# Layer stack: windowed attention, convolutional gated FFNs and a state-space layer

A Trainium2 kernel in Tile, and a series of changes to it. Each change is traced through the code, then its result is given.

Activations are held as eight slices of 128 features by up to 384 tokens, in three token blocks of 384, 384 and 320. `rstd` squares the slices on the scalar engine, sums them into `acc` on the vector engine, reduces across partitions with matmuls against `self.ones` (1/D), takes an inverse square root by Newton steps on the vector engine, and spreads the result over partitions with transposes into `pr`. `pre_norm` returns high and low halves of the scaled input together with `r`, and writes `rb`; `attention` multiplies its query, key and value projections by `rb` or by `r` after the matmuls. Weights stream through the `raw` and `big` slots in the order of `wsrc`, and products accumulate in five `mm` PSUM slots. Tracked reads and writes of each tile give the ordering between engines, and a tile waits for a free slot of its tag before its first write.

## The inputs

The reference program's inputs, by name, type and shape:

~~~text
x_prompt: float32 [1, 1024, 1024]
x_sample: float32 [1, 64, 1024]
cache_k: float32 [1, 1, 128, 4, 64]
cache_v: float32 [1, 1, 128, 4, 64]
state_ssm_re: float32 [1, 1, 64, 64]
state_ssm_im: float32 [1, 1, 64, 64]
cache_conv: float32 [2, 1, 2, 5632]
g_pre_mix: float32 [2, 1024]
g_post_mix: float32 [2, 1024]
g_pre_ffn: float32 [2, 1024]
g_post_ffn: float32 [2, 1024]
w_qkv: float32 [1, 1024, 1536]
b_qkv: float32 [1, 1536]
attn_sinks: float32 [1, 16]
w_o: float32 [1, 1024, 1024]
b_o: float32 [1, 1024]
ssm_lam_re: float32 [1, 64, 64]
ssm_lam_im: float32 [1, 64, 64]
ssm_log_dt: float32 [1, 64]
ssm_b_re: float32 [1, 64, 64, 16]
ssm_b_im: float32 [1, 64, 64, 16]
ssm_c_re: float32 [1, 64, 16, 64]
ssm_c_im: float32 [1, 64, 16, 64]
ssm_d: float32 [1, 1024]
w_glu: float32 [1, 1024, 2048]
b_glu: float32 [1, 2048]
w_up: float32 [2, 1024, 5632]
conv_w: float32 [2, 3, 5632]
conv_b: float32 [2, 5632]
w_down: float32 [2, 2816, 1024]
~~~

## The kernel

This version passes the check below. Parts that the changes do not touch are left out, as marked.

~~~python
import math
from contextlib import ExitStack, contextmanager
import concourse.bass as bass
import concourse.tile as tile
from concourse import mybir
from concourse._compat import with_exitstack
F32 = mybir.dt.float32
F32R = mybir.dt.float32r
I32 = mybir.dt.int32
AF = mybir.ActivationFunctionType
ALU = mybir.AluOpType
AX = mybir.AxisListType
P = 128
D = 1024
KD = 8
SEQ, DEC, PAST = 1024, 64, 512
T = SEQ + DEC
BLK = [(0, 384), (384, 384), (768, 320)]
DFF = 2816
KF = DFF // P
MAGIC = 0x5F3759DF
AHEAD = 2
LOW = 1500
HIGH = 0
NC_ = 137
OBC, OCC, OTB = 128, 320, 576
PRM = 852
class Core:
    def __init__(self, ctx, tc, a):
        self.ctx, self.tc, self.nc, self.a = ctx, tc, tc.nc, a
        nc = self.nc
        pool = lambda n, **k: ctx.enter_context(tc.tile_pool(name=n, bufs=1, **k))
        self.ready, self.wsrc = [], [("w_qk", 8), ("w_qk", 9), ("w_v", 0), ("w_v", 1)] + [("w_qk", m) for m in range(KD)]
        self.wsrc += [("w_o", m) for m in range(KD)]
        for i in range(2):
            for c in range(KF // 2 + 1):
                if c < KF // 2:
                    self.wsrc += [("w_up", i, m + e) for m in (2 * c, 2 * c + 1) for e in (0, KF)]
                if c > 0:
                    self.wsrc += [("w_down", i, 2 * c - 2 + e) for e in range(2)]
            if i == 0:
                self.wsrc += [("w_glu", m + e) for m in range(KD) for e in (0, KD)]
        self.const = pool("const")
        self.wts = pool("wts")
        self.blk = pool("blk")
        self.yp = pool("yp")
        self.tmp = pool("tmp")
        self.small = pool("small")
        self.ps = pool("ps", space=bass.MemoryType.PSUM)
        self.dram = pool("dr", space=bass.MemoryType.DRAM)
        jp = self.col_minus_row()
        self.ident = self.const.tile([P, P], F32, name="ident")
        nc.vector.tensor_scalar(self.ident, jp, 0.0, None, op0=ALU.is_equal)
        self.ones = self.const.tile([P, 1], F32, name="ones")
        nc.vector.memset(self.ones, 1.0 / D)
        pp = a["pp"]
        self.pp = self.const.tile([P, pp.shape[1]], F32, name="ppt")
        nc.gpsimd.dma_start(self.pp, pp)
        self.nsnk = self.const.tile([P, 8], F32, name="nsnk")
        nc.vector.tensor_scalar(self.nsnk, self.pp[:, PPO["snk"]:PPO["snk"] + 8], -1.0, None, op0=ALU.mult)
    def col_minus_row(self):
        jp = self.t4([P, P], "jp", I32)
        self.nc.gpsimd.iota(jp, pattern=[[1, P]], base=0, channel_multiplier=-1)
        return jp
    def bt(self, pool, b, name, dt=F32):
        n = BLK[b][1]
        if b < 2:
            return pool.tile([P, KD, n], dt, name=name, tag=pool.name + "A", bufs=4 if pool is self.blk else 2)
        return pool.tile([P, KD, n], dt, name=name, tag=pool.name + "B", bufs=2 if pool is self.blk else 1)
    def t4(self, shape, name, dt=F32):
        return self.tmp.tile(shape, dt, name=name, tag="t4", bufs=5)
    def big(self, shape, name, dt=F32R):
        return self.wts.tile(shape, dt, name=name, tag="big", bufs=6)
    @contextmanager
    def later(self, n):
        p = self.tc.cur_priority
        self.tc.cur_priority = p + n
        yield
        self.tc.cur_priority = p
    @contextmanager
    def boundary(self):
        with self.tc.tile_pool(name="bd", bufs=1) as self.bd:
            yield
    def n2(self, n, name):
        return self.bd.tile([P, 2, n], F32, name=name, bufs=2)
    def pt(self, shape, name):
        return self.prep.tile(shape, F32, name=name, tag="pt", bufs=2)
    def mm_ps(self, name="mm"):
        return self.ps.tile([P, 512], F32, name=name, tag="mm", bufs=5)
    def sm_ps(self, name="sm"):
        return self.ps.tile([P, 512], F32, name=name, tag="sm", bufs=2)
    @staticmethod
    def staged(units, lag=1):
        live = []
        for u in units + [None] * 8:
            if u is not None:
                live.append(u)
            for v in list(reversed(live)):
                if next(v, StopIteration) is StopIteration:
                    live.remove(v)
    @staticmethod
    def tail_order(n, k):
        return [(m, b) for m in range(n - k) for b in range(3)] + [(m, b) for b in range(3) for m in range(n - k, n)]
    def unit(self, src):
        while len(self.wsrc) and len(self.ready) < 1 + AHEAD:
            x = self.wsrc.pop(0)
            self.ready.append((x, self.load_unit(x)))
        x, w = self.ready.pop(0)
        assert x is src or x == src, "order of use"
        return w
    def load_unit(self, src):
        nc = self.nc
        ap = self.a[src[0]]
        for i in src[1:]:
            ap = ap[i]
        raw = self.wts.tile([P, D], F32, name="raw", bufs=2)
        nc.sync.dma_start(raw, ap)
        w = self.big([P, 2, D], "whl")
        nc.scalar.activation(w[:, 0], raw, AF.Copy)
        nc.vector.tensor_sub(w[:, 1], raw, w[:, 0].bitcast(F32))
        return w
    def mm3(self, out, w, sl, xh, xl, start, stop):
        nc = self.nc
        nc.tensor.matmul(out, w[:, 0, sl], xl, start=start, stop=False)
        nc.tensor.matmul(out, w[:, 0, sl], xh, start=False, stop=False)
        nc.tensor.matmul(out, w[:, 1, sl], xh, start=False, stop=stop)
    def rstd(self, src, n, tag, extra=False, bcast=True):
        nc = self.nc
        acc = self.n2(n, tag)
        nc.scalar.activation(acc, src[:, 0:2], AF.Square)
        for q in range(1, 4):
            sq = self.n2(n, tag)
            nc.scalar.activation(sq, src[:, 2 * q:2 * q + 2], AF.Square)
            nc.vector.tensor_add(acc, acc, sq)
        p0 = self.tc.cur_priority
        self.tc.cur_priority = p0 - HIGH
        cuts = [(c, min(c + P, n)) for c in range(0, n, P)] + ([(n - P, n)] if extra else [])
        pr = self.ps.tile([P, 512], F32, name="pr", tag="sp", bufs=1) if tag == "sqa" else self.sm_ps("pr")
        st = pr[:, 384:]
        for i, (c, e) in enumerate(cuts):
            for h in range(2):
                nc.tensor.matmul(st[:e - c, i:i + 1], acc[:, h, c:e], self.ones, start=h == 0, stop=h == 1)
        nt = len(cuts)
        v = self.small.tile([P, 4, 4], F32, name="nv", bufs=2)
        x, hx, r, t = (v[:, i, :nt] for i in range(4))
        if n % P:
            nc.vector.memset(v, 1.0)
            k = n // P
            nc.vector.tensor_scalar(x[:, :k], st[:, :k], 1e-6, None, op0=ALU.add)
            nc.vector.tensor_scalar(x[:n % P, k:k + 1], st[:n % P, k:k + 1], 1e-6, None, op0=ALU.add)
            if extra:
                nc.vector.tensor_scalar(x[:, k + 1:], st[:, k + 1:nt], 1e-6, None, op0=ALU.add)
        else:
            nc.vector.tensor_scalar(x, st[:, :nt], 1e-6, None, op0=ALU.add)
        ri = r.bitcast(I32)
        nc.vector.tensor_scalar(ri, x.bitcast(I32), 1, None, op0=ALU.logical_shift_right)
        nc.vector.tensor_scalar(hx, x, -0.5, None, op0=ALU.mult)
        nc.vector.tensor_scalar(ri, ri, -1.0, float(MAGIC), op0=ALU.mult, op1=ALU.add)
        for _ in range(3):
            nc.vector.tensor_mul(t, r, r)
            nc.vector.tensor_mul(t, t, hx)
            nc.vector.scalar_tensor_tensor(r, t, 1.5, r, op0=ALU.add, op1=ALU.mult)
        for i, (c, e) in enumerate(cuts[:(n + P - 1) // P] if bcast else []):
            w = e - c
            nc.tensor.transpose(pr[:, c:e], r[:w, i:i + 1].to_broadcast([w, P]), self.ident[:w, :w])
        self.tc.cur_priority = p0
        return pr, r
    def pre_norm(self, xt, b, g, rb, extra=False):
        nc = self.nc
        t0, n = BLK[b]
        hh, hl = self.bt(self.blk, b, "hh", F32R), self.bt(self.blk, b, "hl", F32R)
        for k in range(KD):
            gk = g[:, k:k + 1]
            nc.scalar.activation(hh[:, k], xt[:, k], AF.Copy, scale=gk)
            nc.vector.scalar_tensor_tensor(hl[:, k], xt[:, k], gk, hh[:, k].bitcast(F32), op0=ALU.mult, op1=ALU.subtract)
        pr, r = self.rstd(xt, n, "sqb", extra)
        nc.scalar.activation(rb[:, t0:t0 + n], pr[:, :n], AF.Copy)
        return hh, hl, r
    def post_norm(self, y, b, g, xsrc):
        nc = self.nc
        n = BLK[b][1]
        pr, _ = self.rstd(y, n, "sqa")
        for q in range(4):
            xl = self.n2(n, "xl")
            nc.sync.dma_start(xl, xsrc[:, 2 * q:2 * q + 2])
            for k in range(2 * q, 2 * q + 2):
                nc.vector.scalar_tensor_tensor(y[:, k], y[:, k], g[:, k:k + 1], pr[:, :n], op0=ALU.mult, op1=ALU.mult)
            (nc.gpsimd if q % 2 or b < 2 else nc.vector).tensor_add(y[:, 2 * q:2 * q + 2], y[:, 2 * q:2 * q + 2], xl)
    def ffn(self, i, h, rb, after, side=None):
        nc, tc, a = self.nc, self.tc, self.a
        off = PPO
        cw = lambda j, m: self.pp[:, off["cw"] + (i * 3 + j) * 44 + m:off["cw"] + (i * 3 + j) * 44 + m + 1]
        cb = lambda m: self.pp[:, off["cb"] + i * 44 + m:off["cb"] + i * 44 + m + 1]
        y = [None] * 3
        cst = self.small.tile([P, 44, 2, 2], F32, name="cst", bufs=1)
        def up_start(m):
            w = self.unit(("w_up", i, m))
            u = self.t4([P, T + 4], "u")
            nc.vector.memset(u[:, 0:2], 0.0)
            c0 = off["cc"] + (i * 44 + m) * 2
            nc.vector.tensor_copy(u[:, SEQ + 2:SEQ + 4], self.pp[:, c0:c0 + 2])
            return w, u
        def up_block(w, u, b):
            t0, n = BLK[b]
            ps = self.mm_ps()
            for k in range(KD):
                self.mm3(ps[:, :n], w, slice(k * P, (k + 1) * P), h[b][0][:, k], h[b][1][:, k], k == 0, k == KD - 1)
            np_ = min(n, SEQ - t0)
            nc.vector.tensor_mul(u[:, t0 + 2:t0 + 2 + np_], rb[:, t0:t0 + np_], ps[:, :np_])
            if np_ < n:
                nc.vector.tensor_mul(u[:, SEQ + 4:], rb[:, SEQ:], ps[:, np_:n])
        def up_tile(m):
            if m in first:
                w, u = first.pop(m)
            else:
                w, u = up_start(m)
                for b in range(3):
                    up_block(w, u, b)
            nc.vector.tensor_copy(cst[:, m], bass.AP(tensor=u.tensor, offset=u[:, SEQ:SEQ + 2].offset,
                                                     ap=[u.ap[0], [T + 2 - SEQ, 2], [1, 2]]))
            t = self.t4([P, T + 2], "t")
            nc.scalar.activation(t, u[:, 0:T + 2], AF.Identity, bias=cb(m), scale=cw(0, m))
            nc.vector.scalar_tensor_tensor(t, u[:, 1:T + 3], cw(1, m), t, op0=ALU.mult, op1=ALU.add)
            nc.vector.scalar_tensor_tensor(t, u[:, 2:T + 4], cw(2, m), t, op0=ALU.mult, op1=ALU.add)
            return t
        def g_tile(f):
            ta = up_tile(f)
            nc.scalar.activation(ta, ta, AF.Gelu_apprx_tanh)
            tb = up_tile(KF + f)
            nc.vector.tensor_mul(ta[:, :SEQ], ta[:, :SEQ], tb[:, :SEQ])
            nc.vector.tensor_mul(ta[:, SEQ + 2:], ta[:, SEQ + 2:], tb[:, SEQ + 2:])
            gp = self.big([P, 2, T], "g")
            for s, d, n in ((0, 0, SEQ), (SEQ + 2, SEQ, DEC)):
                nc.scalar.activation(gp[:, 0, d:d + n], ta[:, s:s + n], AF.Copy)
                nc.vector.tensor_sub(gp[:, 1, d:d + n], ta[:, s:s + n], gp[:, 0, d:d + n].bitcast(F32))
            return gp
        def down(c, gs, last):
            ws = [self.unit(("w_down", i, 2 * c + k)) for k in range(2)]
            def part(b):
                t0, n = BLK[b]
                if c == 0:
                    y[b] = self.bt(self.yp, b, "y")
                for m in range(KD):
                    ps = self.mm_ps()
                    for k in range(2):
                        self.mm3(ps[:, :n], ws[k], slice(m * P, (m + 1) * P), gs[k][:, 0, t0:t0 + n], gs[k][:, 1, t0:t0 + n],
                                 k == 0, k == 1)
                    if c == 0:
                        nc.scalar.activation(y[b][:, m], ps[:, :n], AF.Copy)
                    else:
                        nc.vector.tensor_add(y[b][:, m], y[b][:, m], ps[:, :n])
                if last:
                    after(b, y[b])
            for b in range(3):
                part(b)
        first = {m: up_start(m) for m in (0, KF, 1)}
        for b in range(3):
            for w, u in first.values():
                up_block(w, u, b)
        prev = None
        for c in range(KF // 2):
            gs = []
            f_ = 2 * c
            for k in range(2):
                gs.append(g_tile(2 * c + k))
                for _ in range(1 if f_ + k < 3 else 2):
                    if side is not None:
                        with self.later(LOW):
                            next(side, None)
            if prev is not None:
                down(c - 1, prev, False)
            prev = gs
        nc.gpsimd.dma_start(a["o_conv"][i], cst.rearrange("p m s j -> p (m s j)"))
        if side is not None:
            for _ in side:
                pass
            self.hd = []
            self.pms = [self.ssm_pm(q) for q in range(6)]
        with self.boundary():
            down(KF // 2 - 1, prev, True)
    def attention(self, h, rb, after):
        nc, tc, a = self.nc, self.tc, self.a
        off = PPO
        with tc.tile_pool(name="at", bufs=1) as ap:
            kT = ap.tile([P, 2, T + P], F32, name="kT")
            vt = ap.tile([P, 10, 2 * P], F32, name="vt")
            cs = self.big([P, 2, T], "cs", F32)
            bv = self.t4([P, 2 * P], "bv")
            nc.gpsimd.dma_start(cs, a["rope"])
            nc.gpsimd.dma_start(bv, a["b_v"].to_broadcast([P, 2 * P]))
            nc.gpsimd.dma_start(kT[:, :, T:], a["cache_k"])
            nc.gpsimd.dma_start(vt[:, 9], a["cache_v"])
            swap = [i + 8 if i < 8 else i - 8 if i < 16 else i for i in range(32)]
            q = [None] * 3
            def rope_tile(m, dst):
                w = self.unit(("w_qk", m))
                for b, (t0, n) in enumerate(BLK):
                    ps = self.mm_ps()
                    for k in range(KD):
                        self.mm3(ps[:, :n], w, slice(k * P, (k + 1) * P), h[b][0][:, k], h[b][1][:, k], k == 0, k == KD - 1)
                    x = self.t4([P, 2, n], "rx")
                    bc = off["bqkv"] + m
                    nc.vector.tensor_mul(x[:, 0], rb[:, t0:t0 + n], ps[:, :n])
                    nc.scalar.activation(x[:, 0], x[:, 0], AF.Identity, bias=self.pp[:, bc:bc + 1])
                    nc.vector.stream_shuffle(x[:, 1], x[:, 0], swap)
                    nc.gpsimd.tensor_mul(x[:, 1], x[:, 1], cs[:, 1, t0:t0 + n])
                    nc.vector.tensor_mul(x[:, 0], x[:, 0], cs[:, 0, t0:t0 + n])
                    nc.vector.tensor_add(dst(b), x[:, 0], x[:, 1])
            for p in range(2):
                rope_tile(8 + p, lambda b: kT[:, p, BLK[b][0]:BLK[b][0] + BLK[b][1]])
            wv = [self.unit(("w_v", i)) for i in range(2)]
            for tt in range(9):
                b = min(tt // 3, 2)
                o = tt * P - BLK[b][0] if tt < 8 else BLK[2][1] - P
                ps = self.mm_ps()
                for k in range(KD):
                    w, s = wv[k // 4], slice((k % 4) * 256, (k % 4) * 256 + 256)
                    hh, hl = h[b][0][:, k, o:o + P], h[b][1][:, k, o:o + P]
                    nc.tensor.matmul(ps[:, :256], hl, w[:, 0, s], start=k == 0, stop=False)
                    nc.tensor.matmul(ps[:, :256], hh, w[:, 0, s], start=False, stop=False)
                    nc.tensor.matmul(ps[:, :256], hh, w[:, 1, s], start=False, stop=k == KD - 1)
                i = tt - 3 * b if tt < 8 else 3
                nc.vector.scalar_tensor_tensor(vt[:, tt], ps[:, :256], h[b][2][:, i:i + 1], bv, op0=ALU.mult, op1=ALU.add)
            for p in range(2):
                nc.gpsimd.dma_start(a["o_kp"][:, p], kT[:, p, SEQ - P:SEQ])
                nc.gpsimd.dma_start(a["o_ks"][:, p, :64], kT[:, p, T + 64:])
                nc.gpsimd.dma_start(a["o_ks"][:, p, 64:], kT[:, p, SEQ:T])
            nc.gpsimd.dma_start(a["o_vp"], vt[:, 7])
            nc.gpsimd.dma_start(a["o_vs"][:64], vt[64:, 9])
            nc.gpsimd.dma_start(a["o_vs"][64:], vt[64:, 8])
            for b in range(3):
                q[b] = self.bt(self.yp, b, "q")
            for m in range(8):
                rope_tile(m, lambda b: q[b][:, m])
            oh = [None] * 3
            def scores(c, p):
                b = min(c // 6, 2)
                t0 = c * 64 - BLK[b][0]
                odd = c == 16 or c % 2 == 1
                nk = 64 * min(c + 1, 3) if c < 16 else 192
                k0 = max(c - 2, 0) * 64 if c < 16 else SEQ
                if c == 16:
                    tiles = [8, 9]
                elif odd:
                    tiles = [(c - 3) // 2, (c - 1) // 2]
                else:
                    tiles = [(c - 2) // 2, c // 2]
                first = 1 if c < 2 else 0
                qb = self.t4([P, 4, 2, 64], "qb")
                nc.gpsimd.memset(qb[:64, :, 1], 0.0)
                nc.gpsimd.memset(qb[64:, :, 0], 0.0)
                nc.vector.tensor_copy(qb[:64, :, 0], q[b][:64, p * 4:p * 4 + 4, t0:t0 + 64])
                nc.vector.tensor_copy(qb[64:, :, 1], q[b][64:, p * 4:p * 4 + 4, t0:t0 + 64])
                bg = self.big([P, 2, D], "ptT", F32)
                pt = bg[:, 0].rearrange("q (j e k) -> q j e k", j=4, e=4)
                tT = bg[:, 1].rearrange("k (i c) -> k i c", i=2)
                if odd:
                    if c != 1:
                        nc.gpsimd.memset(pt[:, :, 0], 0.0)
                    e0 = 4 - nk // 64
                else:
                    nc.gpsimd.memset(pt[:, :, 3], 0.0)
                    e0 = 3 - nk // 64
                s4 = self.small.tile([P, 5, 4], F32, name="s4", bufs=3)
                mx, nm, sm, es, rr = (s4[:, i] for i in range(5))
                sps = []
                for jj in range(2):
                    ps = self.mm_ps("sps")[:, :2 * nk].rearrange("q (j k) -> q j k", j=2)
                    for j in range(2):
                        nc.tensor.matmul(ps[:, j], qb[:, 2 * jj + j].rearrange("d a q -> d (a q)"), kT[:, p, k0:k0 + nk],
                                         start=True, stop=True)
                    nc.vector.tensor_reduce(mx[:, 2 * jj:2 * jj + 2], ps, axis=AX.X, op=ALU.max)
                    sps.append(ps)
                snk = self.pp[:, off["snk"] + p * 4:off["snk"] + p * 4 + 4]
                nc.vector.scalar_tensor_tensor(nm, mx, -0.125, self.nsnk[:, p * 4:p * 4 + 4], op0=ALU.mult, op1=ALU.min)
                nc.vector.tensor_add(es, snk, nm)
                for j in range(4):
                    nc.scalar.activation(pt[:, j, e0:e0 + nk // 64].rearrange("q e k -> q (e k)"), sps[j // 2][:, j % 2], AF.Exp,
                                         bias=nm[:, j:j + 1], scale=0.125, accum_out=sm[:, j:j + 1])
                nc.scalar.activation(es, es, AF.Exp)
                yield
                nc.vector.tensor_add(sm, sm, es)
                nc.vector.reciprocal(rr, sm)
                pv = pt[:, :, e0:e0 + nk // 64].rearrange("q j e k -> q j (e k)")
                nc.vector.tensor_mul(pv, pv, rr[:, :, None].to_broadcast([P, 4, nk]))
                for i in range(first, 2):
                    ps = self.mm_ps("tps")
                    for j in range(4):
                        nc.tensor.transpose(ps[:, j * P:(j + 1) * P], pt[:, j, 2 * i:2 * i + 2].rearrange("q e k -> q (e k)"),
                                            self.ident)
                    if i == 0:
# ... lines 392 to 396 left out
                for e in range(2):
                    for i in range(first, 2):
                        nc.tensor.matmul(po[64 * e:64 * e + 64, :256],
                                         vt[:, tiles[i], (2 * p + e) * 64:(2 * p + e) * 64 + 64],
                                         tT[:, i].rearrange("k (j a q) -> k a j q", j=4, a=2)[:, e], start=i == first, stop=i == 1)
# ... lines 402 to 424 left out
    def ssm_setup(self):
        nc, a = self.nc, self.a
        NG = 64
        self.prm = self.dram.tile([P, NG, PRM], F32, name="prm")
        self.kd = self.dram.tile([NG * 32, 15, 16], F32, name="kd")
        self.sd = self.dram.tile([P, NG, 2, 16], F32, name="sd")
        self.cf = self.const.tile([P, 5, NG], F32, name="cf")
        self.sg = self.const.tile([P, 2], F32, name="sg")
        nc.vector.memset(self.sg[:64, 0:1], -1.0)
        nc.vector.memset(self.sg[64:, 0:1], 1.0)
        nc.vector.memset(self.sg[:64, 1:2], 1.0)
        nc.vector.memset(self.sg[64:, 1:2], -1.0)
    def ssm_small(self):
        nc, a = self.nc, self.a
        V = nc.vector
        NG = 64
        ta = self.prep.tile([P, 4, 2, 138], F32, name="tab").rearrange("p a b c -> p (a b c)")[:, :12 * NG].rearrange("p (a g) -> p a g", a=12)
        tb = self.prep.tile([P, 4, P], F32, name="t2").rearrange("p a b -> p (a b)")[:, :4 * NG].rearrange("p (a g) -> p a g", a=4)
# ... lines 443 to 447 left out
        MUL, ADD, SUB = ALU.mult, ALU.add, ALU.subtract
        def exp(out, x):
            big = 12582912.0 + 127.0
            ts(T1, x, 1.4426950408889634, MUL, big, ADD)
            ts(T2, T1, big, SUB)
            V.scalar_tensor_tensor(T3, T2, -0.693145751953125, x, op0=MUL, op1=ADD)
            V.scalar_tensor_tensor(T3, T2, -1.42860677e-6, T3, op0=MUL, op1=ADD)
            V.tensor_scalar(T1.bitcast(I32), T1.bitcast(I32), 23, None, op0=ALU.logical_shift_left)
            ts(T2, T3, 1.0 / 40320, MUL)
            for k in range(7, 0, -1):
                V.scalar_tensor_tensor(T2, T2, 1.0 / math.factorial(k), T3, op0=ADD, op1=MUL)
            V.scalar_tensor_tensor(out, T2, 1.0, T1, op0=ADD, op1=MUL)
# ... lines 460 to 528 left out
    def ssm_chunk(self, q):
        nc, a = self.nc, self.a
        G, V = nc.gpsimd, nc.vector
# ... lines 532 to 538 left out
        bc = self.prep.tile([P, 4, 160], F32, name="bc", bufs=1)
        pw = self.prep.tile([P, 4, 2, 16], F32, name="pw")
# ... lines 541 to 546 left out
        t2 = self.prep.tile([P, 4, P], F32, name="t2")
# ... lines 548 to 569 left out
        for e in range(4):
            r = slice(32 * e, 32 * e + 32)
            nc.tensor.matmul(kps[r, 0:16], bb[:, e], ca[:, e], start=True, stop=True)
            nc.tensor.matmul(kps[r, 16:P], bb[:, e], v4(pp[:, :, 0])[:, e].rearrange("p i t -> p t i")[:, 0:7], start=True, stop=True)
        kt = self.prep.tile([P, P + 16], F32, name="kt")
        dm = kt[:, P:]
# ... lines 576 to 589 left out
        for e in range(4):
            nc.tensor.transpose(wps[:, e * P:e * P + P], w[:, e], self.ident)
        b3 = self.pt([P, 4, 192], "b3")
        wv = wps.rearrange("p (g n) -> p g n", g=4)
# ... lines 594 to 596 left out
        tab = self.prep.tile([P, 4, 2, 138], F32, name="tab")
# ... lines 598 to 614 left out
    def ssm_toeplitz(self, q):
        nc = self.nc
        tl, tp = self.pt([P, 8, P], "tl"), self.pt([P, 8, P], "tp")
        kd = self.kd
        for s in range(8):
            src = bass.AP(tensor=kd.tensor, offset=kd[8 * q * 32:8 * q * 32 + 1, 7 - s].offset, ap=[[240, 16], [7680, 8], [1, P]])
            dst = tl.rearrange("(j s) g f -> j s g f", s=8)[:, s]
            nc.sync.dma_start(dst, src)
        nc.scalar.activation(tp.rearrange("p g (i t) -> p g i t", i=16), tl.rearrange("p g (t i) -> p g i t", i=16), AF.Copy)
        nc.sync.dma_start(self.prm[:, 8 * q:8 * q + 8, 0:P], tp)
    def ssm_prep(self):
        self.prep_ctx = self.tc.tile_pool(name="prep", bufs=1)
# ... lines 627 to 637 left out
    def ssm_norm(self, xt, b, g):
# ... lines 639 to 642 left out
        hd = self.dram.tile([D, 8, nb], F32, name=f"hd{b}")
# ... lines 644 to 669 left out
        for i in range(nt):
            w = min(P, n - i * P)
            nc.vector.tensor_scalar(ex[:w, 16 * i:16 * i + w // 8], self.dsel[:w, :w // 8], r[:w, i:i + 1], None, op0=ALU.mult)
            nc.tensor.matmul(ps[:, 16 * i:16 * i + w // 8], self.lsel[:w], ex[:w, 16 * i:16 * i + w // 8], start=True, stop=True)
        if b < 2:
            nc.scalar.activation(self.rs[:, 48 * b:48 * b + 48], ps[:, :48], AF.Copy)
# ... lines 676 to 678 left out
    def ssm_load(self, b):
# ... lines 680 to 682 left out
        for i, ng in enumerate((22, 22, 18, 2)):
            if b == 0:
                if i < 3:
                    u = self.yp.tile([P, ng, NC_], F32, name="U", tag="ypA" if i < 2 else "ypB", bufs=2 if i < 2 else 1)
                else:
                    u = self.sp.tile([P, ng, NC_], F32, name="U3")
# ... lines 689 to 691 left out
            o += ng
            (nc.vector if b == 2 or i % 2 else nc.gpsimd).tensor_mul(u, u, self.rs[:, None, c0:c0 + nb].to_broadcast([P, ng, nb]))
    def ssm_pm(self, q):
        tag, n = (("blkA", 4) if q % 3 < 2 else ("blkB", 2)) if q < 6 else ("big", 6)
        pool = self.blk if q < 6 else self.wts
        pm = pool.tile([P, 2, PRM], F32, name="pm", tag=tag, bufs=n)
        self.nc.sync.dma_start(pm, self.prm[:, 2 * q:2 * q + 2])
        return pm
    def ssm(self, after):
        nc, tc, a = self.nc, self.tc, self.a
        off = PPO
        yd = self.dram.tile([D, 8, NC_], F32, name="yd")
        zh, zl = [None] * 3, [None] * 3
        with tc.tile_pool(name="ss", bufs=1) as sp:
# ... lines 706 to 708 left out
            U = [u[:, g] for u in self.up for g in range(u.shape[1])]
            h0 = sp.tile([P, 64], F32, name="h0")
            nc.gpsimd.dma_start(h0, a["s_h0"])
            fin = sp.tile([P, 2, 64, 2], F32, name="fin")
            ys = [None]
            def batch(q):
# ... lines 715 to 718 left out
                for e in range(2):
                    nc.tensor.matmul(v2(p1)[:, e], pm[:, e, OBC:OBC + P], U[2 * q + e], start=True, stop=True)
                    nc.tensor.matmul(v2(p2)[:, e], pm[:, e, OBC + 64:OBC + 192], U[2 * q + e], start=True, stop=True)
                wk = sp.tile([P, 2, 274], F32, name="wk", bufs=3)
                A, t = v2(wk[:, 0]), v2(wk[:, 1])
# ... lines 724 to 727 left out
                gt = sp.tile([P, 3, 2, 138], F32, name="gt", bufs=3)
# ... lines 729 to 738 left out
                for o in range(2):
                    x = gt[:, 1 + o, :, 128:138]
                    nc.gpsimd.tensor_copy(fin[:, o, 2 * q:2 * q + 2], bass.AP(tensor=x.tensor, offset=x.offset, ap=[x.ap[0], [138, 2], [9, 2]]))
                yield
                p3 = self.sm_ps("p3")
                for e in range(2):
                    nc.tensor.matmul(v2(p3)[:, e], pm[:, e, 0:P], U[2 * q + e], start=True, stop=False)
                    nc.tensor.matmul(v2(p3)[:, e], pm[:, e, OCC:OCC + P], gc[:, e, 0:NC_], start=False, stop=False)
                    nc.tensor.matmul(v2(p3)[:, e], pm[:, e, OCC + P:OCC + 2 * P], gs[:, e, 0:NC_], start=False, stop=True)
                if q % 4 == 0:
                    ys[0] = self.t4([P, 8, NC_], "ys")
# ... lines 750 to 770 left out
            ps = self.sm_ps("fps")
            nc.tensor.matmul(ps[:, :P], perm, fin[:, 1].rearrange("p g s -> p (g s)"), start=True, stop=True)
            fo = sp.tile([P, P], F32, name="fo")
            nc.vector.tensor_add(fo, fin[:, 0].rearrange("p g s -> p (g s)"), ps[:, :P])
# ... lines 775 to 795 left out
PPO = {}
def pp_layout():
    o = 0
    for n, w in (("g", 64), ("snk", 8), ("bqkv", 10), ("bo", 8), ("bglu", 16), ("cw", 2 * 3 * 44), ("cb", 88), ("cc", 176)):
        PPO[n] = o
        o += w
    return o
PPW = pp_layout()
def host_inputs(z):
# ... lines 805 to 840 left out
    cr, ci = (f(z[n])[0].transpose(2, 0, 1) for n in ("ssm_c_re", "ssm_c_im"))
    st = lambda u, v: np.concatenate([u, v], 0)
    dd = np.broadcast_to(f(z["ssm_d"]).reshape(1, 64, 16), (P, 64, 16))
    out["s_bc"] = np.ascontiguousarray(np.concatenate([st(br, bi), st(bi, br), st(cr, ci), st(ci, cr), dd], 2))
    out["s_h0"] = np.ascontiguousarray(np.concatenate([f(z["state_ssm_re"])[0, 0].T, f(z["state_ssm_im"])[0, 0].T], 0))
    out["w_glu"] = unit(f(z["w_glu"])[0])
    out["rope"] = rope.reshape(P, 2, T)
    return out
OUTS = {"o_y": (P, KD, T), "o_conv": (2, P, 176), "o_kp": (P, 2, P), "o_ks": (P, 2, P), "o_vp": (P, 256), "o_vs": (P, 256), "o_st": (P, P)}
def build(tc, a):
    nc = tc.nc
    with ExitStack() as ctx:
# ... lines 853 to 856 left out
        xd = [c.dram.tile([P, KD, T], F32, name=f"x{i}") for i in range(3)]
# ... lines 858 to 869 left out
            def f(b, y):
                c.post_norm(y, b, g(post), xs[b])
                nc.sync.dma_start(xo[b], y)
                if pre == 4:
                    c.ssm_norm(y, b, g(pre))
                elif pre is not None:
                    if b == 0:
                        rb.append(c.t4([P, T], "rb"))
                    nxt[b] = c.pre_norm(y, b, g(pre), rb[0])
# ... lines 879 to 887 left out
def kernel(**inputs):
# ... lines 889 to 893 left out
    a = {k: nc.dram_tensor("in_" + k, v.shape, F32, kind="ExternalInput").ap() for k, v in arr.items()}
    for k, s in OUTS.items():
        a[k] = nc.dram_tensor("out_" + k, s, F32, kind="ExternalOutput").ap()
    with tile.TileContext(nc, schedule_with_timeline_sim=True) as tc:
        build(tc, a)
    r = _run(nc, [{"in_" + k: v for k, v in arr.items()}], core_ids=[0]).results[0]
    y = np.ascontiguousarray(r["out_o_y"].transpose(1, 0, 2).reshape(D, T).T)
    kk = lambda n: np.ascontiguousarray(r[n].transpose(2, 1, 0)).reshape(1, 1, P, 4, 64)
    vv = lambda n: r[n].reshape(1, 1, P, 4, 64)
    st = lambda h, j: np.ascontiguousarray(r["out_o_st"].reshape(2, 64, 64, 2)[h, :, :, j].T)[None, None]
    cv = r["out_o_conv"].reshape(2, P, 44, 2, 2).transpose(3, 0, 4, 2, 1).reshape(2, 2, 1, 2, 5632)
    return (y[None, :SEQ], y[None, SEQ:], kk("out_o_kp"), vv("out_o_vp"), kk("out_o_ks"), vv("out_o_vs"),
            st(0, 0), st(1, 0), st(0, 1), st(1, 1), cv[0], cv[1])
~~~

## The check

Each version is built for the chip and then run in the instruction-level simulator with its race detector on. The run must end, and the outputs must be finite and agree with the reference within bounds. A version can fail by a data race (a PSUM bank conflict among them), a semaphore race, a deadlock, NaN or inf, wrong values, a read of memory that it has not written, or a refusal by the build. The simulator fills memory that was never written with NaN and refuses most reads of bytes that still belong to an earlier tile. Tile gives a tile its slot at its first write; tiles of one tag take their slots in the order in which the code first writes them, while other ready work may be reordered; a deadlock over slots is found when the kernel is built.

## Change 1, to the kernel above

~~~diff
--- before.py
+++ after.py
@@ -21,7 +21,7 @@
 MAGIC = 0x5F3759DF
 AHEAD = 2
 LOW = 1500
-HIGH = 0
+HIGH = 500
 NC_ = 137
 OBC, OCC, OTB = 128, 320, 576
 PRM = 852
@@ -138,10 +138,9 @@
         pr = self.ps.tile([P, 512], F32, name="pr", tag="sp", bufs=1) if tag == "sqa" else self.sm_ps("pr")
         st = pr[:, 384:]
         for i, (c, e) in enumerate(cuts):
-            for h in range(2):
-                nc.tensor.matmul(st[:e - c, i:i + 1], acc[:, h, c:e], self.ones, start=h == 0, stop=h == 1)
+            nc.tensor.matmul(st[:e - c, i:i + 1], acc[:, 0, c:e], self.ones, start=True, stop=True)
         nt = len(cuts)
-        v = self.small.tile([P, 4, 4], F32, name="nv", bufs=2)
+        v = self.small.tile([P, 4, 4], F32, name="nv" + tag, bufs=1)
         x, hx, r, t = (v[:, i, :nt] for i in range(4))
         if n % P:
             nc.vector.memset(v, 1.0)
~~~

The change raises `HIGH` to 500, replaces the two accumulating matmuls per cut in `rstd` with one over `acc[:, 0]`, and gives the `nv` tile a name per `tag` with one buffer. Two things are to be checked: whether the column sums in `st` cover the squares of all eight slices of `src`, and whether each `r` returned by `pre_norm` can stay live until its last reader without blocking the next.

The first `Square` fills `acc` from slices 0 and 1, and each `nc.vector.tensor_add(acc, acc, sq)` adds the next pair half to half. `acc[:, 0]` ends with slices 0, 2, 4, 6 and `acc[:, 1]` with the odd ones. The one matmul reads `acc[:, 0]`, so `st` misses half the squares. That fault needs a run to show, while slots are settled at the build.

Tag `nvsqb` has one slot. Block 0's `r` is read last by the `vt[:, tt]` line for `tt` 0 to 2, so block 1's `v` waits for those reads. Without block 1's `r`, `rb[:, 384:768]` is not written.

In `attention` the two key `rope_tile` calls take six `mm` tiles. The second waits for that part of `rb`. Its `rx` stays unwritten, and the four later `rx` tiles must follow it in tag `t4`. Tiles two to six therefore hold all five `mm` slots. The V projection's first tile is the seventh and gets none, so block 0's `r` is never read there. The circle is closed: deadlock.

Verdict: it deadlocks.

Result: the version deadlocked.

~~~text
DeadlockException: Deadlock detected!
Tile nvsqb_189 (needed by I-190, InstTensorScalarPtr from kernel.py::153) is waiting for a slot of tag 'nvsqb' (without tag= or offset=, a tile's tag is its name) of pool 'small' (bufs=1); all of that tag's slots are held by nvsqb_133.
Tile mm_510 (needed by I-511, InstMatmult from kernel.py::318) is waiting for a slot of tag 'mm' (without tag= or offset=, a tile's tag is its name) of pool 'ps' (bufs=5); all of that tag's slots are held by mm_335, mm_367, mm_404, mm_436, mm_468.
Tile whl_859 (needed by I-860, InstActivation from kernel.py::119) is waiting for a slot of tag 'big' of pool 'wts' (bufs=6); all of that tag's slots are held by cs_282, whl_300, whl_401, whl_502, whl_507, whl_758.
[cut]
~~~

## Change 2, to the kernel above

~~~diff
--- before.py
+++ after.py
@@ -21,7 +21,7 @@
 MAGIC = 0x5F3759DF
 AHEAD = 2
 LOW = 1500
-HIGH = 0
+HIGH = 500
 NC_ = 137
 OBC, OCC, OTB = 128, 320, 576
 PRM = 852
@@ -138,10 +138,9 @@
         pr = self.ps.tile([P, 512], F32, name="pr", tag="sp", bufs=1) if tag == "sqa" else self.sm_ps("pr")
         st = pr[:, 384:]
         for i, (c, e) in enumerate(cuts):
-            for h in range(2):
-                nc.tensor.matmul(st[:e - c, i:i + 1], acc[:, h, c:e], self.ones, start=h == 0, stop=h == 1)
+            nc.tensor.matmul(st[:e - c, i:i + 1], acc[:, 0, c:e], self.ones, start=True, stop=True)
         nt = len(cuts)
-        v = self.small.tile([P, 4, 4], F32, name="nv", bufs=2)
+        v = self.small.tile([P, 4, 4], F32, name="nv" + tag, bufs=1 if tag == "sqa" else 3)
         x, hx, r, t = (v[:, i, :nt] for i in range(4))
         if n % P:
             nc.vector.memset(v, 1.0)
~~~

The change raises `HIGH` to 500, uses one matmul per cut over `acc[:, 0]` in `rstd`, and splits `nv` by `tag`, with one buffer for `sqa` and three otherwise. Two things are to be checked: whether the `nv` buffers suffice for every `r` that is live at once, and whether `acc[:, 0]` holds the sum of squares of all eight slices when the matmul reads it.

Each block's `pre_norm` takes one `v` under name `nvsqb`, which has three buffers. `attention` reads `h[b][2]` of blocks 0, 1 and 2 in the `vt[:, tt]` line, so three `r` are live and each has its own slot. `post_norm` drops its `r` (`pr, _`), so the last reader of its `v` is a transpose inside `rstd`, and one `nvsqa` slot turns over block by block. `HIGH` moves scheduling priority only. The slots hold.

`nc.scalar.activation(acc, src[:, 0:2], AF.Square)` puts slice 0 in `acc[:, 0]` and slice 1 in `acc[:, 1]`. The three `tensor_add(acc, acc, sq)` add slices 2, 4, 6 to the first half and 3, 5, 7 to the second. No line joins the halves, and the single matmul with `start=True, stop=True` reads `acc[:, 0]` alone.

`self.ones` is still 1/D for D = 1024, but only 512 squares per token reach `st`. With equal energy per slice the mean square is halved and `r` is about 1.41 times too large. Every normalisation scales by it, so the outputs are wrong.

Verdict: it gives wrong values.

Result: the version gave wrong values.

~~~text
output 0 (1, 1024, 1024): relative error 7.969e-01 (under 2e-2 is asked for); farthest at (0, 309, 388): 10.539816856384277 for 0.9339679479598999
output 1 (1, 64, 1024): relative error 9.491e-01 (under 2e-2 is asked for); farthest at (0, 3, 420): -9.392839431762695 for 0.15620160102844238
output 2 (1, 1, 128, 4, 64): relative error 4.162e-01 (under 2e-2 is asked for); farthest at (0, 0, 11, 1, 30): -5.503462791442871 for -3.692962646484375
output 3 (1, 1, 128, 4, 64): relative error 4.159e-01 (under 2e-2 is asked for); farthest at (0, 0, 112, 0, 58): -5.584392070770264 for -3.808756113052368
output 4 (1, 1, 128, 4, 64): relative error 2.974e-01 (under 2e-2 is asked for); farthest at (0, 0, 116, 0, 42): -5.890511512756348 for -3.9556636810302734
[cut]
~~~

## Change 3, to the kernel above

~~~diff
--- before.py
+++ after.py
@@ -132,16 +132,16 @@
             sq = self.n2(n, tag)
             nc.scalar.activation(sq, src[:, 2 * q:2 * q + 2], AF.Square)
             nc.vector.tensor_add(acc, acc, sq)
+        nc.vector.tensor_add(acc[:, 0], acc[:, 0], acc[:, 1])
         p0 = self.tc.cur_priority
         self.tc.cur_priority = p0 - HIGH
         cuts = [(c, min(c + P, n)) for c in range(0, n, P)] + ([(n - P, n)] if extra else [])
         pr = self.ps.tile([P, 512], F32, name="pr", tag="sp", bufs=1) if tag == "sqa" else self.sm_ps("pr")
         st = pr[:, 384:]
         for i, (c, e) in enumerate(cuts):
-            for h in range(2):
-                nc.tensor.matmul(st[:e - c, i:i + 1], acc[:, h, c:e], self.ones, start=h == 0, stop=h == 1)
+            nc.tensor.matmul(st[:e - c, i:i + 1], acc[:, 0, c:e], self.ones, start=True, stop=True)
         nt = len(cuts)
-        v = self.small.tile([P, 4, 4], F32, name="nv", bufs=2)
+        v = self.small.tile([P, 4, 4], F32, name="nv" + tag, bufs=1)
         x, hx, r, t = (v[:, i, :nt] for i in range(4))
         if n % P:
             nc.vector.memset(v, 1.0)
@@ -185,7 +185,7 @@
             nc.sync.dma_start(xl, xsrc[:, 2 * q:2 * q + 2])
             for k in range(2 * q, 2 * q + 2):
                 nc.vector.scalar_tensor_tensor(y[:, k], y[:, k], g[:, k:k + 1], pr[:, :n], op0=ALU.mult, op1=ALU.mult)
-            (nc.gpsimd if q % 2 or b < 2 else nc.vector).tensor_add(y[:, 2 * q:2 * q + 2], y[:, 2 * q:2 * q + 2], xl)
+            (nc.vector if q % 2 else nc.gpsimd).tensor_add(y[:, 2 * q:2 * q + 2], y[:, 2 * q:2 * q + 2], xl)
     def ffn(self, i, h, rb, after, side=None):
         nc, tc, a = self.nc, self.tc, self.a
         off = PPO
~~~

The change folds `acc[:, 1]` into `acc[:, 0]`, uses one matmul per cut, names `nv` by `tag` with one buffer each, and alternates the `post_norm` add between engines. Two things are to be checked: whether one `nv` slot for `sqb` lets all three blocks' `r` reach their readers in `attention`, and whether each add of `xl` into `y` follows the scaling of both its slices.

Both `v` tags get `bufs=1`. `pre_norm` returns `r`, a view of its `v`, and `attention` reads it as `h[b][2][:, i:i + 1]` in the `vt[:, tt]` line. Block 0's slot is free only after `tt` 0, 1 and 2. Block 1's first write, `tensor_scalar(x, st[:, :nt], ...)`, waits for it, so block 1's transposes and `rb[:, 384:768]` wait too.

The key projections run `rope_tile` for two tiles over three blocks, which is six `mm` tiles ahead of V. The first drains against `rb[:, 0:384]`. The second needs the missing part of `rb`, so its `rx` is not written, and no later `rx` may be first written before it. `mm` tiles two to six stay unread in five slots out of five. The seventh, `ps` for `tt` 0, has no slot, so block 0's `r` is never released and the circle is closed.

In `post_norm` the add reads `y[:, 2 * q:2 * q + 2]`, which both passes of the `k` loop wrote. `y` and `xl` are SBUF tiles, so either engine may do it, ordered by that dependence. The first place alone deadlocks the build.

Verdict: it deadlocks.

Result: the version deadlocked.

~~~text
DeadlockException: Deadlock detected!
Tile nvsqb_191 (needed by I-192, InstTensorScalarPtr from kernel.py::154) is waiting for a slot of tag 'nvsqb' (without tag= or offset=, a tile's tag is its name) of pool 'small' (bufs=1); all of that tag's slots are held by nvsqb_134.
Tile mm_513 (needed by I-514, InstMatmult from kernel.py::319) is waiting for a slot of tag 'mm' (without tag= or offset=, a tile's tag is its name) of pool 'ps' (bufs=5); all of that tag's slots are held by mm_338, mm_370, mm_407, mm_439, mm_471.
Tile whl_862 (needed by I-863, InstActivation from kernel.py::119) is waiting for a slot of tag 'big' of pool 'wts' (bufs=6); all of that tag's slots are held by cs_285, whl_303, whl_404, whl_505, whl_510, whl_761.
[cut]
~~~

## Change 4, to the kernel above

~~~diff
--- before.py
+++ after.py
@@ -21,7 +21,7 @@
 MAGIC = 0x5F3759DF
 AHEAD = 2
 LOW = 1500
-HIGH = 0
+HIGH = 500
 NC_ = 137
 OBC, OCC, OTB = 128, 320, 576
 PRM = 852
@@ -138,10 +138,9 @@
         pr = self.ps.tile([P, 512], F32, name="pr", tag="sp", bufs=1) if tag == "sqa" else self.sm_ps("pr")
         st = pr[:, 384:]
         for i, (c, e) in enumerate(cuts):
-            for h in range(2):
-                nc.tensor.matmul(st[:e - c, i:i + 1], acc[:, h, c:e], self.ones, start=h == 0, stop=h == 1)
+            nc.tensor.matmul(st[:e - c, i:i + 1], acc[:, 0, c:e], self.ones, start=True, stop=True)
         nt = len(cuts)
-        v = self.small.tile([P, 4, 4], F32, name="nv", bufs=2)
+        v = self.small.tile([P, 4, 4], F32, name="nv" + tag, bufs=1 if tag == "sqa" else 3)
         x, hx, r, t = (v[:, i, :nt] for i in range(4))
         if n % P:
             nc.vector.memset(v, 1.0)
@@ -185,7 +184,7 @@
             nc.sync.dma_start(xl, xsrc[:, 2 * q:2 * q + 2])
             for k in range(2 * q, 2 * q + 2):
                 nc.vector.scalar_tensor_tensor(y[:, k], y[:, k], g[:, k:k + 1], pr[:, :n], op0=ALU.mult, op1=ALU.mult)
-            (nc.gpsimd if q % 2 or b < 2 else nc.vector).tensor_add(y[:, 2 * q:2 * q + 2], y[:, 2 * q:2 * q + 2], xl)
+            (nc.vector if q % 2 else nc.gpsimd).tensor_add(y[:, 2 * q:2 * q + 2], y[:, 2 * q:2 * q + 2], xl)
     def ffn(self, i, h, rb, after, side=None):
         nc, tc, a = self.nc, self.tc, self.a
         off = PPO
~~~

The change raises `HIGH` to 500, uses one matmul per cut over `acc[:, 0]`, splits `nv` by `tag` with one or three buffers, and alternates the `post_norm` add between vector and gpsimd. Two things are to be checked: whether the single matmul's operand carries the squares of every slice of `src`, and whether the adds of `xl` remain ordered with the writes and reads of `y` on either engine.

The two halves of `acc` are filled by pairs: `src[:, 2 * q:2 * q + 2]` puts the even slice in half 0 and the odd slice in half 1. After three `tensor_add(acc, acc, sq)` half 0 holds slices 0, 2, 4, 6 and half 1 holds 1, 3, 5, 7. The matmul over `acc[:, 0, c:e]` is the only read of `acc` after the sums, and no line adds half 1 into half 0. `st` gets 512 of 1024 squares per token, still scaled by 1/1024. At equal energy the mean square is halved and `r` grows by about the square root of 2.

In `post_norm` both `k` passes write the pair of slices that the add then reads and rewrites, and `xl` comes from its own transfer. These are tracked dependences, so they hold for `nc.vector` at odd `q` and `nc.gpsimd` at even `q`. Neither operand lies in PSUM. The adds are sound.

Three `nvsqb` buffers cover the three live `r`, so the build ends. The run then scales every block by the oversized `r`, and the values are wrong.

Verdict: it gives wrong values.

Result: the version gave wrong values.

~~~text
output 0 (1, 1024, 1024): relative error 7.969e-01 (under 2e-2 is asked for); farthest at (0, 309, 388): 10.539815902709961 for 0.9339673519134521
output 1 (1, 64, 1024): relative error 9.491e-01 (under 2e-2 is asked for); farthest at (0, 3, 420): -9.392839431762695 for 0.15619969367980957
output 2 (1, 1, 128, 4, 64): relative error 4.162e-01 (under 2e-2 is asked for); farthest at (0, 0, 11, 1, 30): -5.503462791442871 for -3.6929633617401123
output 3 (1, 1, 128, 4, 64): relative error 4.159e-01 (under 2e-2 is asked for); farthest at (0, 0, 112, 0, 58): -5.584392070770264 for -3.8087549209594727
output 4 (1, 1, 128, 4, 64): relative error 2.974e-01 (under 2e-2 is asked for); farthest at (0, 0, 116, 0, 42): -5.890511512756348 for -3.9556632041931152
[cut]
~~~

## Change 5, to the kernel above

~~~diff
--- before.py
+++ after.py
@@ -132,16 +132,16 @@
             sq = self.n2(n, tag)
             nc.scalar.activation(sq, src[:, 2 * q:2 * q + 2], AF.Square)
             nc.vector.tensor_add(acc, acc, sq)
+        nc.vector.tensor_add(acc[:, 0], acc[:, 0], acc[:, 1])
         p0 = self.tc.cur_priority
         self.tc.cur_priority = p0 - HIGH
         cuts = [(c, min(c + P, n)) for c in range(0, n, P)] + ([(n - P, n)] if extra else [])
         pr = self.ps.tile([P, 512], F32, name="pr", tag="sp", bufs=1) if tag == "sqa" else self.sm_ps("pr")
         st = pr[:, 384:]
         for i, (c, e) in enumerate(cuts):
-            for h in range(2):
-                nc.tensor.matmul(st[:e - c, i:i + 1], acc[:, h, c:e], self.ones, start=h == 0, stop=h == 1)
+            nc.tensor.matmul(st[:e - c, i:i + 1], acc[:, 0, c:e], self.ones, start=True, stop=True)
         nt = len(cuts)
-        v = self.small.tile([P, 4, 4], F32, name="nv", bufs=2)
+        v = self.small.tile([P, 4, 4], F32, name="nv" + tag, bufs=1 if tag == "sqa" else 3)
         x, hx, r, t = (v[:, i, :nt] for i in range(4))
         if n % P:
             nc.vector.memset(v, 1.0)
~~~

The change adds `acc[:, 1]` into `acc[:, 0]` in `rstd`, uses one matmul per cut over `acc[:, 0]`, and splits `nv` by `tag`, with one buffer for `sqa` and three otherwise. Two things are to be checked: whether `st` receives every square exactly once, and whether the `nv` slots let every `r` used in `attention` stay live until its last read without a deadlock.

After the three `tensor_add(acc, acc, sq)`, `acc[:, 0]` holds slices 0, 2, 4, 6 and `acc[:, 1]` holds 1, 3, 5, 7. The new add makes `acc[:, 0]` the sum of all eight, and the matmul reads only that half, so each square enters once with weight 1/D. Each cut writes its own column of `st` with `start=True, stop=True`. The Trainium skill's PSUM page says that such a start clears written bits over the bank, in the quadrants it writes, and leaves data, so earlier columns survive later cuts. The transposes write `pr[:, c:e]`, below column 384, clear of `st`.

`attention` reads `h[b][2]` for blocks 0, 1 and 2, and `nvsqb` has three slots. No block's `v` waits for the V projection, so all three parts of `rb` are written and the `mm` tiles of `rope_tile` drain. Of what `pre_norm` gives, `ffn` reads only `h[b][0]`, `h[b][1]` and `rb`, so there `r` ends with its transposes. `ssm_norm` reads `r` inside its own call, in the `ex` lines. `post_norm` discards `r`, and its single `nvsqa` slot is freed by transposes that depend on no later block. Both places hold.

Verdict: it passes the check.

Result: the version passed the check.

## Change 6, to the kernel above

~~~diff
--- before.py
+++ after.py
@@ -21,7 +21,7 @@
 MAGIC = 0x5F3759DF
 AHEAD = 2
 LOW = 1500
-HIGH = 0
+HIGH = 500
 NC_ = 137
 OBC, OCC, OTB = 128, 320, 576
 PRM = 852
@@ -132,6 +132,7 @@
             sq = self.n2(n, tag)
             nc.scalar.activation(sq, src[:, 2 * q:2 * q + 2], AF.Square)
             nc.vector.tensor_add(acc, acc, sq)
+        nc.vector.tensor_add(acc[:, 0], acc[:, 0], acc[:, 1])
         p0 = self.tc.cur_priority
         self.tc.cur_priority = p0 - HIGH
         cuts = [(c, min(c + P, n)) for c in range(0, n, P)] + ([(n - P, n)] if extra else [])
@@ -185,7 +186,7 @@
             nc.sync.dma_start(xl, xsrc[:, 2 * q:2 * q + 2])
             for k in range(2 * q, 2 * q + 2):
                 nc.vector.scalar_tensor_tensor(y[:, k], y[:, k], g[:, k:k + 1], pr[:, :n], op0=ALU.mult, op1=ALU.mult)
-            (nc.gpsimd if q % 2 or b < 2 else nc.vector).tensor_add(y[:, 2 * q:2 * q + 2], y[:, 2 * q:2 * q + 2], xl)
+            (nc.vector if q % 2 else nc.gpsimd).tensor_add(y[:, 2 * q:2 * q + 2], y[:, 2 * q:2 * q + 2], xl)
     def ffn(self, i, h, rb, after, side=None):
         nc, tc, a = self.nc, self.tc, self.a
         off = PPO
~~~

The change raises `HIGH` to 500, adds `acc[:, 1]` into `acc[:, 0]` before the matmuls in `rstd`, and alternates the `post_norm` add between vector and gpsimd. Two things are to be checked: whether the adds of `xl` into `y` stay ordered with the scaling before them on either engine, and whether the matmuls over both values of `h` sum each square exactly once into `st`.

For each `q`, the inner loop runs `scalar_tensor_tensor` on slices 2q and 2q+1 of `y`, and the add then reads and rewrites that same pair with `xl`. The reads of `y` and of the transferred `xl` are tracked, so the add waits for both scalings and for its transfer, on `nc.vector` at odd `q` or `nc.gpsimd` at even `q`. `y` and `xl` are SBUF tiles, and the add does not touch `pr` in PSUM. `HIGH` alters priority, not dependences. The first place holds.

`acc[:, 0]` collects slices 0, 2, 4, 6 and `acc[:, 1]` slices 1, 3, 5, 7. The new line turns `acc[:, 0]` into the sum of all eight and leaves `acc[:, 1]` as it was. The matmul loop keeps `for h in range(2)`, with `start=h == 0, stop=h == 1`. The first pass puts all eight slices in `st`, and the second adds the odd four again.

At equal energy `st` is 1.5 times the mean square, and `r` is about 0.816 of its value. `rb`, `vt` and the scaling of `y` carry that factor, so the outputs are wrong.

Verdict: it gives wrong values.

Result: the version gave wrong values.

~~~text
output 0 (1, 1024, 1024): relative error 3.240e-01 (under 2e-2 is asked for); farthest at (0, 369, 526): -2.3640356063842773 for -6.713239669799805
output 1 (1, 64, 1024): relative error 2.961e-01 (under 2e-2 is asked for); farthest at (0, 59, 269): 3.650787115097046 for 6.65380859375
output 2 (1, 1, 128, 4, 64): relative error 1.834e-01 (under 2e-2 is asked for); farthest at (0, 0, 73, 0, 50): 3.672184467315674 for 4.466559886932373
output 3 (1, 1, 128, 4, 64): relative error 1.833e-01 (under 2e-2 is asked for); farthest at (0, 0, 112, 0, 58): -3.0726377964019775 for -3.8087549209594727
output 4 (1, 1, 128, 4, 64): relative error 1.305e-01 (under 2e-2 is asked for); farthest at (0, 0, 104, 1, 25): 3.4732754230499268 for 4.272168159484863
[cut]
~~~
